# A change to a kernel

A Trainium2 kernel in Tile. Each change is traced through the code before it is run; then its result is given, and at the end why.

## The inputs

From the reference program:

~~~python
D_MODEL = 1024
BATCH = 1
SEQ = 512
DEPTH = 1
DEC_BATCH = 1
DEC_SEQ = 1024
PAST_LEN = 128
GRID_W = 64
HEAD_DIM = 64
A_HEADS = 8
A_KV_HEADS = 2
A_GROUP = A_HEADS // A_KV_HEADS
B_HEADS = 8
NA_ROWS_MAX = 8
NA_COLS = 16
Q_BLOCK = 128
D_FF = 4 * D_MODEL
ROPE_THETA = 10000.0
ALPHA = (2 * DEPTH) ** 0.25
BETA = (8 * DEPTH) ** -0.25
EPS = 1e-6
A_Q = A_HEADS * HEAD_DIM
A_KV = A_KV_HEADS * HEAD_DIM
B_W = B_HEADS * HEAD_DIM
N_IN = A_Q + 2 * A_KV + 3 * B_W + 2 * D_MODEL
SPLIT_POINTS = [A_Q, A_Q + A_KV, A_Q + 2 * A_KV, A_Q + 2 * A_KV + B_W,
                A_Q + 2 * A_KV + 2 * B_W, A_Q + 2 * A_KV + 3 * B_W,
                A_Q + 2 * A_KV + 3 * B_W + D_MODEL]
RPB_R = 2 * NA_ROWS_MAX - 1
RPB_C = 2 * NA_COLS - 1
kernel_name = "hybrid_gqa_natten_deepnorm_encoder"
_drawn_inputs = setup_inputs
def setup_inputs(seed: int = 0) -> dict:
    key = jax.random.key(seed)
    ks = jax.random.split(key, 20)
    f32 = jnp.float32
    nrm = lambda k, shape, s: jax.random.normal(k, shape, f32) * s
    return {
        "x_prompt": nrm(ks[0], (BATCH, SEQ, D_MODEL), 1.0),
        "x_sample": nrm(ks[1], (DEC_BATCH, DEC_SEQ, D_MODEL), 1.0),
        "c_prompt": nrm(ks[2], (BATCH, D_MODEL), 1.0),
        "c_sample": nrm(ks[3], (DEC_BATCH, D_MODEL), 1.0),
        "w_ada": nrm(ks[4], (DEPTH, D_MODEL, 6 * D_MODEL), 0.5 * D_MODEL ** -0.5),
        "b_ada": nrm(ks[5], (DEPTH, 6 * D_MODEL), 0.02),
        "w_in": nrm(ks[6], (DEPTH, D_MODEL, N_IN), D_MODEL ** -0.5),
        "q_norm_a": 1.0 + nrm(ks[7], (DEPTH, HEAD_DIM), 0.05),
        "k_norm_a": 1.0 + nrm(ks[8], (DEPTH, HEAD_DIM), 0.05),
        "rpb_b": nrm(ks[9], (DEPTH, B_HEADS, RPB_R, RPB_C), 0.1),
        "w_out_a": nrm(ks[10], (DEPTH, A_Q, D_MODEL), A_Q ** -0.5),
        "w_out_b": nrm(ks[11], (DEPTH, B_W, D_MODEL), B_W ** -0.5),
        "w_out": nrm(ks[12], (DEPTH, D_MODEL, D_MODEL), BETA * D_MODEL ** -0.5),
        "ln_mix_g": 1.0 + nrm(ks[13], (DEPTH, D_MODEL), 0.05),
        "ln_mix_b": nrm(ks[14], (DEPTH, D_MODEL), 0.02),
        "w_ff1": nrm(ks[15], (DEPTH, D_MODEL, D_FF), D_MODEL ** -0.5),
        "w_ff2": nrm(ks[16], (DEPTH, D_FF, D_MODEL), BETA * D_FF ** -0.5),
        "ln_ff_g": 1.0 + nrm(ks[17], (DEPTH, D_MODEL), 0.05),
        "ln_ff_b": nrm(ks[18], (DEPTH, D_MODEL), 0.02),
    }
def setup_inputs(seed=0):
    import zlib
    import numpy as np
    out = dict(_drawn_inputs(seed))
    spreads = {}
    factors = {'q_norm_a': 8.0, 'k_norm_a': 8.0, 'rpb_b': 8.0, 'ln_mix_b': 2.807, 'ln_ff_b': 2.909}
    for name, (base, spread) in spreads.items():
        noise = np.random.default_rng([zlib.crc32(name.encode()), seed]).standard_normal(out[name].shape)
        drawn = base * np.exp(spread * noise) if base else spread * noise
        out[name] = __import__('jax').numpy.asarray(drawn.astype(out[name].dtype))
    for name, factor in factors.items():
        out[name] = (out[name] * factor).astype(out[name].dtype)
    return out
~~~

## The kernel

This version passes the check below. Parts that the changes do not touch are left out, as marked.

~~~python
# ... lines 1 to 4 stand in the diff
from concourse import mybir
from concourse.masks import make_identity
from concourse._compat import with_exitstack
F32 = mybir.dt.float32
F32R = mybir.dt.float32r
BF16 = mybir.dt.bfloat16
AF = mybir.ActivationFunctionType
ALU = mybir.AluOpType
AX = mybir.AxisListType
P = 128
D = 1024
KT = D // P
CH = 512
TT = CH // P
GW = 64
HD = 64
FF = 4096
ALPHA = 2.0 ** 0.25
EPS = 1e-6
KC0 = (0, 8, 24, 32)
RPB_W = 1009
# ... lines 26 to 35 stand in the diff
        self.ctx, self.tc, self.nc, self.a = ctx, tc, tc.nc, a
    @staticmethod
    def weave(*gens):
        live = [[0.0, i, g] for i, g in enumerate(gens)]
        while live:
            e = min(live)
            try:
# ... lines 43 to 48 stand in the diff
        def rest():
            yield first
            yield from g
        return rest()
    @staticmethod
    def chain(*parts):
        total, done = float(sum(w for _, w in parts)), 0.0
        for g, w in parts:
            for x in g:
                yield (done + w * x) / total
            done += w
    def pool(self, name, side="left", bufs=1, **kw):
        st = ExitStack()
        p = st.enter_context(self.tc.tile_pool(name=name, bufs=bufs, side=side, reuse_waits="tile", **kw))
        return p, st
    def wunit(self, src, pool=None, tag="", bufs=4, gain=None, raws=None, engine=None):
# ... lines 65 to 68 left out
            raw = self.W.tile([P, D], F32, tag="wraw", name="wraw", bufs=3)
# ... lines 70 to 72 left out
        hi = (pool or self.W).tile([P, D], F32R, tag="whi" + tag, name="whi", bufs=bufs)
        lo = (pool or self.W).tile([P, D], F32R, tag="wlo" + tag, name="wlo", bufs=bufs)
        nc.scalar.activation(hi, raw, AF.Copy)
        (engine or nc.vector).tensor_tensor(lo, raw, hi, op=ALU.subtract)
        return hi, lo
    def stream(self, srcs, ahead=AHEAD, **kw):
        srcs, units = list(srcs), []
        for i in range(len(srcs)):
            while len(units) < min(i + 1 + ahead, len(srcs)):
                units.append(self.wunit(srcs[len(units)], **kw))
            yield units[i]
    def load_twice(self, dst, src):
        for h in range(2):
            self.nc.sync.dma_start(dst[h * 64:(h + 1) * 64].bitcast(F32), src)
    def mm3(self, out, l, r, start, stop):
        mm = self.nc.tensor.matmul
# ... lines 89 to 96 stand in the diff
    def rstd_steps(self, pool, out, var, scale, n):
        nc = self.nc
        ve = pool.tile([P, n], F32, tag="rs_v", name="rs_v", bufs=4)
        t = pool.tile([P, n], F32, tag="rs_t", name="rs_t", bufs=4)
        nc.vector.tensor_scalar(ve, var, scale, EPS, op0=ALU.mult, op1=ALU.add)
# ... lines 102 to 121 left out
            yield
    def ln_stats(self, pool, xts, tag):
        out = []
# ... lines 125 to 142 stand in the diff
        self.ctx.enter_context(_)
        C = self.C
        self.W, W_st = self.pool("wts")
        self.ctx.enter_context(W_st)
        self.dr = self.ctx.enter_context(tc.tile_pool(name="dr", bufs=1, space=bass.MemoryType.DRAM))
        self.ident = C.tile([P, P], F32, name="ident")
        make_identity(nc, self.ident)
# ... lines 150 to 178 left out
        ahead = sums(0)
# ... lines 180 to 206 left out
    def mod_rest(self, n0, n1):
        for nt in range(n0, n1):
            w = self.W.tile([P, D], F32, tag="wraw", name="wraw", bufs=3)
            self.nc.sync.dma_start(w, self.a["wada"][nt - 16])
            self.mod_column(nt, w, self.cpool)
            yield (nt + 1.0 - n0) / (n1 - n0)
# ... lines 213 to 229 left out
    def u_load(self, ch, pool, t):
        seq, t0 = ch
        xt = pool.tile([P, D], F32, tag="xt", name="xt", bufs=8)
        self.nc.sync.dma_start(xt, self.x[seq][t0 + t * P:t0 + (t + 1) * P, :])
        return xt
    def u_norm(self, xts, pool):
        ln = []
        for _ in self.ln_steps(pool, xts, "u", ln):
            yield
        mv, rs = ln
# ... lines 240 to 253 stand in the diff
        for j in range(nu):
            hi, lo = next(ws)
            hv = hi.rearrange("p (k n) -> p k n", n=n)
            lv = lo.rearrange("p (k n) -> p k n", n=n)
            for t in range(TT):
# ... lines 259 to 267 stand in the diff
        for c, U in enumerate(Us):
            for k in range(KT):
                self.mm3(ps[c], (hi[:, k * P:(k + 1) * P], lo[:, k * P:(k + 1) * P]), U[k], k == 0, k == KT - 1)
        return ps
    def stack(self, pool, src, dsts, scale=None, perm=False):
        nc = self.nc
        for j in range(2):
            t = pool.tile([P, CH], F32R, tag="stk", name="stk", bufs=3)
            a, b = (slice(0, 64), slice(64, 128)) if j == 0 else (slice(64, 128), slice(0, 64))
            s = src[a]
            if perm:
                s = s.rearrange("p (r b c) -> p b r c", b=4, c=16)
                v = t.rearrange("p (b r c) -> p b r c", b=4, c=16)
            else:
                v = t
            nc.scalar.activation(v[a], s, AF.Copy, scale=1.0 if scale is None else scale)
            if scale is None:
                nc.vector.tensor_tensor(v[b], s, v[a], op=ALU.subtract)
            else:
                nc.vector.scalar_tensor_tensor(v[b], s, scale, v[a], op0=ALU.mult, op1=ALU.subtract)
            nc.sync.dma_start(dsts[j], t.bitcast(F32))
    def rope_norm(self, pool, rq, rk):
        nc = self.nc
        rs, steps = [], []
        for xs, nh in ((rq, 8), (rk, 2)):
# ... lines 293 to 296 left out
                q = pool.tile([P, 512], F32, tag="rt", name="rt", bufs=2)[:, :nh * HD]
# ... lines 298 to 312 left out
        t2 = pool.tile([P, 512], F32, tag="rt", name="rt", bufs=2)[:, :n]
        cb = cg.unsqueeze(1).broadcast_to([P, nh, HD])
        sb = sg.unsqueeze(1).broadcast_to([P, nh, HD]).rearrange("p h (i two) -> p h i two", two=2)
# ... lines 316 to 322 left out
    def rope_tables(self, pool, t0):
# ... lines 324 to 328 left out
        for nm in ("q_norm", "k_norm"):
# ... lines 330 to 336 left out
            t = pool.tile([P, 2, TT, HD], F32, tag="t" + nm, name="rtab", bufs=1)
            for j in range(2):
                nc.gpsimd.tensor_tensor(t[:, j], cs[:, j], g[:, j].unsqueeze(1).broadcast_to([P, TT, HD]), op=ALU.mult)
# ... lines 340 to 362 stand in the diff
            nc.scalar.activation(r, ps[t], AF.Copy)
            rq.append(r)
        rk = []
# ... lines 366 to 374 stand in the diff
            rk.append(r)
            vh = pool.tile([P, 2, 2, HD], F32R, tag="vhl", name="vhl", bufs=2)
            pv = ps[t][:, 128:256].rearrange("p (k d) -> p k d", d=HD)
            nc.scalar.activation(vh[:, :, 0, :], pv, AF.Copy)
            nc.vector.tensor_tensor(vh[:, :, 1, :], pv, vh[:, :, 0, :], op=ALU.subtract)
            r = t0 + t * P
# ... lines 381 to 383 left out
        def q_rope(t):
            q2.append(self.rope(pool, rq[t], 8, rs[0][:, t * 8:t * 8 + 8], tq[:, 0, t], tq[:, 1, t]))
        def k_rope(t):
            k2.append(self.rope(pool, rk[t], 2, rs[1][:, t * 2:t * 2 + 2], tk[:, 0, t], tk[:, 1, t]))
        def q_stack(hp):
# ... lines 389 to 412 stand in the diff
        for t in range(TT):
            v = pool.tile([P, CH], F32, tag="vb", name="vb", bufs=2)
            nc.scalar.activation(v, ps[t], AF.Copy)
            r = t0 // GW + 2 * t
            for hp in range(4):
# ... lines 418 to 431 stand in the diff
        T = self.T[seq]
        s = self.scr[seq]
# ... lines 434 to 444 stand in the diff
                V = pool.tile([P, nk, P], F32R, tag="V", name="V", bufs=2)
                nc.sync.dma_start(V.bitcast(F32), s["va"][:, kv * P:(kv + 1) * P].rearrange("(k p) d -> p k d", p=P))
                KV[kv] = (K, V)
            if h not in Qs:
# ... lines 449 to 519 stand in the diff
        s = self.scr[seq]
        rows = T // GW
        nrt = rows // 8
        KR = 12 if nrt > 1 else 8
        ng, NK = KR // 4, KR * 32
        mask = pool.tile([P, nrt * 4, NK], BF16, name="mask")
        nc.gpsimd.dma_start(mask, a["mask%d" % seq])
        heads, vals = {}, {}
        def load(h):
            if h in heads:
                return heads[h]
            if h % 2 == 0:
                V = pool.tile([P, 4, rows // 4, P], F32, tag="V", name="V", bufs=2)
                src = s["vb"][h // 2]
                for i in range(4):
                    vr = V[i * 32:(i + 1) * 32]
                    for b in range(4):
                        c0 = i * GW + KC0[b]
                        nc.sync.dma_start(vr[:, b], src[c0:c0 + 32])
                vals[h // 2] = V
            Q = pool.tile([P, T], F32R, tag="Q", name="Q", bufs=2)
            nc.sync.dma_start(Q.bitcast(F32), s["qb"][h])
            K = []
            for r in range(2):
                k = pool.tile([P, T], F32R, tag=f"K{r}", name="K", bufs=2)
                o = 64 * (r if h % 2 == 0 else 1 - r)
                self.load_twice(k, s["kb"][h][o:o + 64, :])
                K.append(k.rearrange("p (r c) -> p r c", c=GW))
            heads[h] = (Q, K)
            return heads[h]
        def load_bias(h):
            W = pool.tile([P, RPB_W], F32, tag="Wb", name="Wb", bufs=3)
# ... lines 552 to 555 left out
        def bias(h, rt, b):
            W = tables[h]
            ro = 4 * rt - 8 * rt + 7
            f0 = 1471 - 64 * (ro + 4) - (KC0[b] - 16 * b + 15) - 16
            wm = pool.tile([P, NK], F32, tag="wm", name="wm", bufs=4)
            wv = bass.AP(tensor=W.tensor, offset=W.offset + f0, ap=[list(W.ap[0]), [-64, KR], [-1, 32]])
# ... lines 562 to 630 stand in the diff
        nc.vector.scalar_tensor_tensor(x, x, rs, b, op0=ALU.mult, op1=ALU.add)
    def out_merge(self, ch, pool, M):
        nc, a = self.nc, self.a
        seq, t0 = ch
        sl = slice(t0, t0 + CH)
        s = self.scr[seq]
        O = []
        for nm in ("oa", "ob"):
            for k in range(4):
                raw = self.W.tile([P, CH], F32, tag="wraw", name="wraw", bufs=3)
                nc.sync.dma_start(raw, s[nm][k * P:(k + 1) * P, sl])
                oh = pool.tile([P, CH], F32R, tag="oh", name="oh", bufs=8)
                ol = pool.tile([P, CH], F32R, tag="ol", name="ol", bufs=8)
                nc.scalar.activation(oh, raw, AF.Copy)
                nc.vector.tensor_tensor(ol, raw, oh, op=ALU.subtract)
                O.append((oh, ol))
        ws = self.primed(self.stream(a["wab"][n] for n in range(KT)))
        yield 0.0
        for n, (hi, lo) in enumerate(ws):
            ts = []
            for j in range(2):
# ... lines 652 to 658 stand in the diff
                    nc.scalar.activation(g, g, AF.Sigmoid)
                nc.vector.tensor_tensor(g, ps, g, op=ALU.mult)
                ts.append(g)
            nc.gpsimd.tensor_tensor(ts[0], ts[0], ts[1], op=ALU.add)
            mh = pool.tile([P, CH], F32R, tag="mh", name="mh", bufs=8)
            ml = pool.tile([P, CH], F32R, tag="ml", name="ml", bufs=8)
            nc.scalar.activation(mh, ts[0], AF.Copy)
            nc.vector.tensor_tensor(ml, ts[0], mh, op=ALU.subtract)
            M.append((mh, ml))
            yield (n + 1.0) / KT
    def out_mix(self, ch, M, R, pool, cst):
        nc, a = self.nc, self.a
        seq, t0 = ch
        g1 = cst.tile([P, D], F32, tag="g1", name="g1")
        nc.sync.dma_start(g1, self.grow[seq, 0].partition_broadcast(P))
        ws = self.primed(self.stream(a["wo"][i] for i in range(8)))
        yield
        R.extend(pool.tile([P, D], F32, tag="r", name="r", bufs=4) for _ in range(TT))
# ... lines 677 to 695 left out
        seq, t0 = ch
        s = self.scr[seq]
        sl = slice(t0, t0 + CH)
        ln = []
        for i, _ in enumerate(self.ln_steps(pool, R, "o", ln)):
# ... lines 701 to 707 left out
        for i, _ in enumerate(self.ln_steps(pool, R, "p", ln)):
# ... lines 709 to 713 left out
        for kt in range(KT):
# ... lines 715 to 718 left out
        seq, t0 = ch
        U = []
        for k in range(KT):
            raw = self.W.tile([P, CH], F32, tag="wraw", name="wraw", bufs=3)
            nc.sync.dma_start(raw, self.scr[seq]["u2"][k][:, t0:t0 + CH])
            uh = upool.tile([P, CH], F32R, tag="uh" + tag, name="uh", bufs=8)
            ul = upool.tile([P, CH], F32R, tag="ul" + tag, name="ul", bufs=8)
# ... lines 726 to 729 left out
    def ff(self, chs, Us, ws, pool, ypool, cst):
        nc, a = self.nc, self.a
        G = 4
        Y = None
        ng = FF // P // G
        steps, done = float(ng * (G + 1) * len(chs)), 0
# ... lines 736 to 743 left out
                        x1 = self.W.tile([P, D], F32, tag="wraw", name="wraw", bufs=3)
# ... lines 745 to 805 left out
        seq, t0 = ch
# ... lines 807 to 818 left out
    def scratch(self):
        self.scr = []
        for q in range(2):
            T = self.T[q]
            t = lambda nm, sh: self.dr.tile(sh, F32, name=f"{nm}{q}")
            self.scr.append(dict(
                qa=[t(f"qa{h}_", [P, T]) for h in range(8)], ka=[t(f"ka{h}_", [P, T]) for h in range(2)],
                va=t("va_", [T, 2 * P]), qb=[t(f"qb{h}_", [P, T]) for h in range(8)],
                kb=[t(f"kb{h}_", [P, T]) for h in range(8)], vb=[t(f"vb{h}_", [256, T // 256, P]) for h in range(4)],
                g=[t(f"g{i}_", [P, T]) for i in range(16)], oa=t("oa_", [512, T]), ob=t("ob_", [512, T]),
                x1=t("x1_", [T, D]), u2=[t(f"u2{i}_", [P, T]) for i in range(KT)]))
    def run(self):
# ... lines 831 to 833 left out
        self.T = (512, 1024)
        self.setup()
        self.scratch()
        pc = (0, 0)
        scs = [(1, 0), (1, 512)]
        def psum(name, **kw):
# ... lines 840 to 845 stand in the diff
                base = 0.0 if name == "g" else GQ[seq]
                for x in f(seq, tmp, psp):
# ... lines 848 to 854 stand in the diff
        xp, xS_st = self.pool("xt")
        tmp, st = self.pool("pPt")
# ... lines 857 to 863 stand in the diff
            next(first)
            if b >= 3 and b % 2:
                next(proj)
        self.weave(first)
        mp_st.close()
        def lead():
# ... lines 870 to 872 left out
            for i, _ in enumerate(self.u_norm(XS[0], xp)):
                yield 0.8 + 0.02 * i
        def sample_u():
            norm = self.u_norm(XS[1], xp)
            for kt in range(KT):
# ... lines 878 to 923 stand in the diff
        cst, cst_st = self.pool("oc")
        self.lnmg = cst.tile([P, D], F32, name="lnmg")
        self.lnmb = cst.tile([P, D], F32, name="lnmb")
        nc.sync.dma_start(self.lnmg, a["lnmg"].partition_broadcast(P))
        nc.sync.dma_start(self.lnmb, a["lnmb"].partition_broadcast(P))
        chs = [pc] + scs
        R = []
        mix = self.out_mix(pc, M, R, tmp, cst)
        next(mix)
        for i, c in enumerate(chs):
# ... lines 934 to 940 stand in the diff
            if ahead:
                mix = self.out_mix(chs[i + 1], M, R, tmp, cst)
                def merge():
                    for x in ahead:
# ... lines 945 to 951 left out
        hp, h_st = self.pool("fh", side="right")
        yp, y_st = self.pool("fy", side="right")
        late = {}
# ... lines 955 to 957 left out
        ws = self.stream(w1 + w1 + w1[-4:], pool=wp, tag="1", bufs=2, ahead=1)
# ... lines 959 to 967 left out
        US = [self.ff_load(scs[0], late["u"], "s"), self.ff_load(scs[1], upF, "p")]
# ... lines 969 to 983 left out
    nrt = rows // 8
    KR = 12 if nrt > 1 else 8
    m = np.full((P, nrt * 4, KR, 32), NEG, np.float32)
    for rt in range(nrt):
# ... lines 988 to 1039 left out
    got = r.results[0]
    return (got["out_y_prompt"][None], got["out_y_sample"][None])
~~~

## The check

Each version is built for the chip and then run in the instruction-level simulator with its race detector on. The run must end, and the outputs must be finite and agree with the reference within bounds. A version can fail by a data race, a semaphore race, a deadlock, NaN or inf, wrong values, a read of memory that it has not written, or a refusal by the build. The simulator fills memory that was never written with NaN and refuses most reads of bytes that still belong to an earlier tile. Tile gives a tile its slot at its first write; tiles of one tag take their slots in the order in which the code first writes them, while other ready work may be reordered; a deadlock over slots is found when the kernel is built. The race detector takes semaphore waits and drains, with what follows from them, as order. Queue order serves between TensorE's matmuls and transposes, except in the row-tile case below; on another engine it does not order a compute instruction's write after an earlier compute instruction's read, whatever the distance. It also counts as data races, when nothing orders them, two engines on one PSUM bank and 32-partition quadrant, reads included; two matmuls from different row tiles of one tiling mode into one bank and quadrant; and two Pool instructions in which different Q7 cores both read or both write the same 16 partitions, the cores being counted from each operand's start partition. A wait on an engine's compute instruction covers its earlier compute instructions. Most reads of SBUF or PSUM bytes last written under another tensor's name are refused, padding included.

## Change 1, to the kernel above

~~~diff
--- before.py
+++ after.py
@@ -1,4 +1,5 @@
 from contextlib import ExitStack
+from functools import partial
 import numpy as np
 import concourse.bass as bass
 import concourse.tile as tile
@@ -26,10 +27,11 @@
 NM = 26
 MK = 3
 LN = 0.35
-GL = 0.06
 AHEAD = 1
-GQ = (0.55, 0.55)
-AT = (1.1, 0.94)
+GQ = (0.55, 0.58)
+AT = (1.02, 0.96)
+LEAD = 0.04
+GAP = 8
 NEG = -1e30
 class Kern:
     def __init__(self, ctx, tc, a):
@@ -43,6 +45,18 @@
                 e[0] = next(e[2]) or 0.0
             except StopIteration:
                 live.remove(e)
+    @staticmethod
+    def share(g, total):
+        for i, _ in enumerate(g):
+            yield (i + 1.0) / total
+    @staticmethod
+    def coarse(g):
+        for x in g:
+            if x is not None:
+                yield x
+    def in_order(self, *gens):
+        with self.tc.manual_schedule(engines={mybir.EngineType.PE}):
+            self.weave(*gens)
     @staticmethod
     def primed(g):
         first = next(g)
@@ -89,8 +103,19 @@
         mm(out, l[0], r[0], start=start, stop=False)
         mm(out, l[0], r[1], start=False, stop=False)
         mm(out, l[1], r[0], start=False, stop=stop)
+    def mm3s(self, out, l, r, start, stop):
+        mm = self.nc.tensor.matmul
+        for i, (x, y) in enumerate(((l[0], r[0]), (l[0], r[1]), (l[1], r[0]))):
+            mm(out, x, y, start=start and i == 0, stop=stop and i == 2)
+            if self.small:
+                self.small.pop(0)()
+            yield
+    def drain(self):
+        while self.small:
+            self.small.pop(0)()
     def dps(self):
-        return self.psD.tile([P, CH], F32, tag="D", name="D")
+        self.nd += 1
+        return self.psD[self.nd % len(self.psD)].tile([P, CH], F32, tag="D", name="D")
     def rstd(self, pool, out, var, scale, n):
         for _ in self.rstd_steps(pool, out, var, scale, n):
             pass
@@ -125,18 +150,24 @@
         for _ in self.ln_steps(pool, xts, tag, out, len(xts)):
             pass
         return out
-    def mod_tile(self, pool, xns, s, sh0, sc0, kt, vector=False):
+    def mod_tile(self, *args, **kw):
+        for x in self.mod_steps(*args, **kw):
+            pass
+        return x
+    def mod_steps(self, pool, xns, s, sh0, sc0, kt, vector=False):
         nc = self.nc
         ps = self.dps()
         for t in range(TT):
             nc.tensor.transpose(ps[:, t * P:(t + 1) * P], xns[t][:, kt * P:(kt + 1) * P], self.ident)
+            if t < TT - 1:
+                yield
         u = pool.tile([P, CH], F32, tag="uf", name="uf", bufs=3)
         sc, sh = (self.modc[:, s, c + kt:c + kt + 1] for c in (sc0, sh0))
         if vector:
             nc.vector.tensor_scalar(u, ps, sc, sh, op0=ALU.mult, op1=ALU.add)
         else:
             nc.scalar.activation(u, ps, AF.Identity, scale=sc, bias=sh)
-        return u
+        yield u
     def setup(self):
         nc, tc, a = self.nc, self.tc, self.a
         self.C, _ = self.pool("const")
@@ -240,14 +271,20 @@
         for t in range(TT):
             self.nc.vector.tensor_scalar(xts[t], xts[t], mv[:, t, 0:1], rs[:, t:t + 1], op0=ALU.subtract, op1=ALU.mult)
             yield
-    def u_tile(self, seq, xns, pool, upool, U, kt):
-        nc = self.nc
-        u = self.mod_tile(pool, xns, seq, 0, 8, kt, seq == 0)
+    def u_tile(self, *args):
+        for _ in self.u_steps(*args):
+            pass
+    def u_steps(self, seq, xns, pool, upool, U, kt):
+        nc = self.nc
+        for u in self.mod_steps(pool, xns, seq, 0, 8, kt, seq == 0):
+            if u is None:
+                yield
         uh = upool.tile([P, CH], F32R, tag="uh", name="uh")
         ul = upool.tile([P, CH], F32R, tag="ul", name="ul")
         nc.scalar.activation(uh, u, AF.Copy)
         nc.vector.tensor_tensor(ul, u, uh, op=ALU.subtract)
         U.append((uh, ul))
+        yield
     def tokmajor(self, U, ws, kper, n, ps):
         ps.extend(self.dps() for _ in range(TT))
         nu = KT // kper
@@ -259,9 +296,15 @@
                 for i in range(kper):
                     k = j * kper + i
                     uh, ul = U[k]
-                    self.mm3(ps[t][:, :n], (uh[:, t * P:(t + 1) * P], ul[:, t * P:(t + 1) * P]),
-                             (hv[:, i, :], lv[:, i, :]), k == 0, k == KT - 1)
-            yield
+                    yield from self.mm3s(ps[t][:, :n], (uh[:, t * P:(t + 1) * P], ul[:, t * P:(t + 1) * P]),
+                                         (hv[:, i, :], lv[:, i, :]), k == 0, k == KT - 1)
+            yield j
+    def wstats(self, hi_lo, U, out):
+        hi, lo = hi_lo
+        ps = self.dps()
+        for k in range(KT):
+            yield from self.mm3s(ps, (hi[:, k * P:(k + 1) * P], lo[:, k * P:(k + 1) * P]), U[k], k == 0, k == KT - 1)
+        out.append(ps)
     def wstat(self, hi_lo, Us):
         hi, lo = hi_lo
         ps = [self.dps() for _ in Us]
@@ -340,23 +383,27 @@
             out.append(t)
         return out
     def pair_stack(self, pool, q2s, hp, dsts):
-        ps = self.dps()
-        for t in range(TT):
-            self.nc.tensor.transpose(ps[:, t * P:(t + 1) * P], q2s[t][:, hp * P:(hp + 1) * P], self.ident)
-        self.stack(pool, ps, dsts)
+        got = []
+        def turn(t):
+            if t == 0:
+                got.append(self.dps())
+            self.nc.tensor.transpose(got[0][:, t * P:(t + 1) * P], q2s[t][:, hp * P:(hp + 1) * P], self.ident)
+            if t == TT - 1:
+                self.stack(pool, got[0], dsts)
+        self.small.extend(partial(turn, t) for t in range(TT))
     def proj(self, ch, U, pool):
         nc, a = self.nc, self.a
         seq, t0 = ch
         sl = slice(t0, t0 + CH)
         s = self.scr[seq]
         ws = self.stream([a["wq"][i] for i in range(4)] + [a["wkv"][i] for i in range(2)]
-                         + [a["wst"][i] for i in range(8)] + [a["wvb"][i] for i in range(4)])
+                         + [a["wvb"][i] for i in range(4)] + [a["wst"][i] for i in range(8)])
         tq, tk = self.rope_tables(pool, t0)
         done = 0
         ps = []
-        for _ in self.tokmajor(U, ws, 2, 512, ps):
-            done += 1
-            yield done / 18.0
+        for x in self.tokmajor(U, ws, 2, 512, ps):
+            done += x is not None
+            yield x if x is None else done / 18.0
         rq = []
         for t in range(TT):
             r = pool.tile([P, 512], F32, tag="rq", name="rq", bufs=4)
@@ -366,9 +413,9 @@
         norm = self.rope_norm(pool, rq, rk)
         next(norm)
         ps = []
-        for _ in self.tokmajor(U, ws, 4, 256, ps):
-            done += 1
-            yield done / 18.0
+        for x in self.tokmajor(U, ws, 4, 256, ps):
+            done += x is not None
+            yield x if x is None else done / 18.0
         for t in range(TT):
             r = pool.tile([P, P], F32, tag="rk", name="rk", bufs=4)
             nc.scalar.activation(r, ps[t][:, 0:128], AF.Copy)
@@ -389,24 +436,17 @@
             self.pair_stack(pool, q2, hp, [s["qa"][2 * hp + j][:, sl] for j in range(2)])
         def k_stack(_):
             self.pair_stack(pool, k2, 0, [s["ka"][j][:, sl] for j in range(2)])
-        todo = {2: [(q_rope, 0)], 3: [(q_rope, 1), (k_rope, 0)], 4: [(q_rope, 2), (k_rope, 1)],
-                5: [(q_rope, 3), (k_rope, 2)], 6: [(k_rope, 3)],
-                7: [(q_stack, 0)], 8: [(q_stack, 1)], 9: [(q_stack, 2)], 10: [(q_stack, 3)], 11: [(k_stack, 0)]}
-        for i in range(8):
-            ps = self.wstat(next(ws), [U])[0]
-            if i < 4:
-                self.stack(pool, ps, [s["qb"][2 * i + j][:, sl] for j in range(2)], perm=True)
-            else:
-                self.stack(pool, ps, [s["kb"][2 * (i - 4) + j][:, sl] for j in range(2)], scale=0.125)
-            if i == 2:
+        todo = {2: [(q_rope, 0)], 3: [(q_rope, 1)], 4: [(q_rope, 2), (k_rope, 0)], 5: [(q_rope, 3), (k_rope, 1)],
+                6: [(k_rope, 2), (k_rope, 3)], 7: [(k_stack, 0), (q_stack, 0)], 8: [(q_stack, 1)], 9: [(q_stack, 2)],
+                10: [(q_stack, 3)]}
+        ps = []
+        for j in self.tokmajor(U, ws, 2, 512, ps):
+            if j is None:
+                yield
+                continue
+            if j == 2:
                 rs = next(norm)
-            for f, x in todo.get(i, ()):
-                f(x)
-            done += 1
-            yield done / 18.0
-        ps = []
-        for j, _ in enumerate(self.tokmajor(U, ws, 2, 512, ps)):
-            for f, x in todo.get(8 + j, ()):
+            for f, x in todo.get(j, ()):
                 f(x)
             done += 1
             yield done / 18.0
@@ -418,14 +458,30 @@
                 for i in range(2):
                     c0 = (r % 4 + i) * GW
                     nc.sync.dma_start(s["vb"][hp][c0:c0 + GW, r // 4], v[i * GW:(i + 1) * GW, hp * P:(hp + 1) * P])
+        for i in range(8):
+            ps = []
+            yield from self.wstats(next(ws), U, ps)
+            ps = ps[0]
+            if i < 4:
+                self.stack(pool, ps, [s["qb"][2 * i + j][:, sl] for j in range(2)], perm=True)
+            else:
+                self.stack(pool, ps, [s["kb"][2 * (i - 4) + j][:, sl] for j in range(2)], scale=0.125)
+            for f, x in todo.get(4 + i, ()):
+                f(x)
+            done += 1
+            yield done / 18.0
+        self.drain()
     def gates(self, chs, Us, pool, func):
         nc, a = self.nc, self.a
         for i, w in enumerate(self.stream(a["wst"][8 + i] for i in range(16))):
-            ps = self.wstat(w, Us)
-            for (seq, t0), p in zip(chs, ps):
+            for (seq, t0), U in zip(chs, Us):
+                ps = []
+                yield from self.wstats(w, U, ps)
                 g = pool.tile([P, CH], F32, tag="gst", name="gst", bufs=2)
-                nc.scalar.activation(g, p, func)
+                nc.scalar.activation(g, ps[0], func)
                 nc.sync.dma_start(self.scr[seq]["g"][i][:, t0:t0 + CH], g)
+                for _ in range(GAP if len(self.psD) == 1 else 0):
+                    yield
             yield (i + 1) / 16.0
     def gqa(self, seq, pool, psp):
         nc = self.nc
@@ -434,11 +490,12 @@
         nh, nk = T // CH, T // P
         blocks = [(kv, h, qc) for kv in range(2) for h in range(4 * kv, 4 * kv + 4) for qc in range(nh)]
         KV, Qs = {}, {}
+        LAG, DEPTH = (1, 2) if nh > 1 else (0, 1)
         def load(kv, h):
             if kv is not None and kv not in KV:
                 K = []
                 for r in range(2):
-                    k = pool.tile([P, T], F32R, tag=f"K{r}", name="K", bufs=1)
+                    k = pool.tile([P, T], F32R, tag=f"K{r}", name="K", bufs=2)
                     o = 64 * (r if kv == 0 else 1 - r)
                     self.load_twice(k, s["ka"][kv][o:o + 64, :])
                     K.append(k)
@@ -449,71 +506,105 @@
                 Q = pool.tile([P, T], F32R, tag="Q", name="Q", bufs=2)
                 nc.sync.dma_start(Q.bitcast(F32), s["qa"][h])
                 Qs[h] = Q
-            return KV[kv][0] if kv is not None else None, Qs[h]
-        def softmax(blk, qt):
+        def scores(blk, qt):
             kv, h, qc = blk
-            K, Q = load(kv, h)
-            S = psp.tile([P, T], F32, tag="S", name="S", bufs=2 if nh == 1 else 1)
+            K, Q = KV[kv][0], Qs[h]
+            got = []
             q = Q[:, qc * CH + qt * P:qc * CH + (qt + 1) * P]
-            for k in range(nh):
-                for r in range(2):
-                    nc.tensor.matmul(S[:, k * CH:(k + 1) * CH], q, K[r][:, k * CH:(k + 1) * CH],
-                                     start=r == 0, stop=r == 1)
-            m = pool.tile([P, 1], F32, tag="m", name="m", bufs=4)
-            nc.vector.tensor_reduce(m, S[:, :T], axis=AX.X, op=ALU.max, negate=True)
-            p = pool.tile([P, T], F32, tag="P", name="P", bufs=8 if nh > 1 else 7)
-            z = pool.tile([P, 1], F32, tag="z", name="z", bufs=4)
-            nc.scalar.activation(p, S[:, :T], AF.Exp, bias=m, scale=1.0, accum_out=z)
-            nc.vector.reciprocal(z, z)
-            if qt % 2:
-                nc.vector.tensor_scalar(p, p, z, None, op0=ALU.mult)
-            else:
-                nc.scalar.activation(p, p, AF.Copy, scale=z)
-            return p
-        def values(blk, Ps, acc, k):
+            def product(k, r):
+                if not got:
+                    got.append(psp.tile([P, T], F32, tag="S", name="S", bufs=2))
+                nc.tensor.matmul(got[0][:, k * CH:(k + 1) * CH], q, K[r][:, k * CH:(k + 1) * CH],
+                                 start=r == 0, stop=r == 1)
+            def softmax():
+                S = got[0]
+                m = pool.tile([P, 1], F32, tag="m", name="m", bufs=4)
+                nc.vector.tensor_reduce(m, S[:, :T], axis=AX.X, op=ALU.max, negate=True)
+                p = pool.tile([P, T], F32, tag="P", name="P", bufs=8 + LAG)
+                z = pool.tile([P, 1], F32, tag="z", name="z", bufs=4)
+                nc.scalar.activation(p, S[:, :T], AF.Exp, bias=m, scale=1.0, accum_out=z)
+                nc.vector.reciprocal(z, z)
+                if qt % 2:
+                    nc.vector.tensor_scalar(p, p, z, None, op0=ALU.mult)
+                else:
+                    nc.scalar.activation(p, p, AF.Copy, scale=z)
+                Ps[blk].append(p)
+            return [partial(product, k, r) for k in range(nh) for r in range(2)], softmax
+        def turns(blk, k):
+            got = []
+            def turn(qt):
+                if not got:
+                    got.append(psp.tile([P, CH], F32, tag="T", name="T", bufs=1 if nh == 1 else 2))
+                nc.tensor.transpose(got[0][:, qt * P:(qt + 1) * P], Ps[blk][qt][:, k * P:(k + 1) * P], self.ident)
+            def split():
+                tp = got[0]
+                ph = pool.tile([P, CH], F32R, tag="ph", name="ph", bufs=2 + DEPTH)
+                pl = pool.tile([P, CH], F32R, tag="pl", name="pl", bufs=2 + DEPTH)
+                nc.scalar.activation(ph, tp, AF.Copy)
+                nc.vector.tensor_tensor(pl, tp, ph, op=ALU.subtract)
+                pend.append((blk, k, ph, pl))
+            return [partial(turn, qt) for qt in range(TT)], split
+        def products():
+            blk, k, ph, pl = pend.pop(0)
             V = KV[blk[0]][1]
-            tp = psp.tile([P, CH], F32, tag="T", name="T", bufs=1 if nh == 1 else 2)
-            for qt in range(TT):
-                nc.tensor.transpose(tp[:, qt * P:(qt + 1) * P], Ps[qt][:, k * P:(k + 1) * P], self.ident)
-            ph = pool.tile([P, CH], F32R, tag="ph", name="ph", bufs=3)
-            pl = pool.tile([P, CH], F32R, tag="pl", name="pl", bufs=3)
-            nc.scalar.activation(ph, tp, AF.Copy)
-            nc.vector.tensor_tensor(pl, tp, ph, op=ALU.subtract)
-            flush()
-            pend.append((acc, V, k, ph, pl))
-        pend = []
-        def flush():
-            if pend:
-                acc, V, k, ph, pl = pend.pop()
-                nc.tensor.matmul(acc, V[:, k, :], ph, start=k == 0, stop=False)
-                nc.tensor.matmul(acc, V[:, k, :], pl, start=False, stop=k == nk - 1)
-        def finish(blk, acc):
-            flush()
+            def product(i, p):
+                if k == 0 and i == 0:
+                    acc[blk] = psp.tile([P, CH], F32, tag="A", name="A", bufs=1)
+                nc.tensor.matmul(acc[blk], V[:, k, :], p, start=k == 0 and i == 0, stop=k == nk - 1 and i == 1)
+            return [partial(product, 0, ph), partial(product, 1, pl)], (blk if k == nk - 1 else None)
+        def finish(blk):
             kv, h, qc = blk
+            a = acc.pop(blk)
             t = pool.tile([64, CH], F32, tag="ot", name="ot", bufs=1)
-            nc.scalar.activation(t, acc[64:128], AF.Copy)
+            nc.scalar.activation(t, a[64:128], AF.Copy)
             o = pool.tile([64, CH], F32, tag="o", name="o", bufs=2)
-            nc.vector.tensor_tensor(o, acc[0:64], t, op=ALU.add)
+            nc.vector.tensor_tensor(o, a[0:64], t, op=ALU.add)
             nc.sync.dma_start(s["oa"][h * 64:(h + 1) * 64, qc * CH:(qc + 1) * CH], o)
+        Ps, acc, pend = {b: [] for b in blocks}, {}, []
         load(*blocks[0][:2])
-        yield GL
-        prev = None
-        n = float(len(blocks) + 1)
-        for i, blk in enumerate(blocks + [None]):
-            acc = psp.tile([P, CH], F32, tag="A", name="A", bufs=1) if prev else None
-            Ps = []
-            for qt in range(TT):
-                if blk:
-                    Ps.append(softmax(blk, qt))
-                    if qt == 1 and i + nh < len(blocks):
-                        load(None, blocks[i + nh][1])
-                if prev:
-                    for k in range(qt * nk // TT, (qt + 1) * nk // TT):
-                        values(prev[0], prev[1], acc, k)
-                yield (i + (qt + 1) / TT) / n
-            if prev:
-                finish(prev[0], acc)
-            prev = (blk, Ps) if blk else None
+        yield LEAD
+        kq = nk // TT
+        first = [(b, qt) for b in blocks for qt in range(TT)]
+        second = [None] * (TT + LAG) + [(b, k) for b in blocks for k in range(nk)]
+        second[:TT + LAG] = [None] * (kq * (TT + LAG))
+        steps = len(second) // kq + 1
+        for i in range(steps):
+            bigs, softmax = [], None
+            if i < len(first):
+                blk, qt = first[i]
+                if qt == 1:
+                    n = i // TT
+                    if n + 1 < len(blocks):
+                        load(blocks[n + 1][0], blocks[n + 1][1])
+                    if n + nh < len(blocks):
+                        load(None, blocks[n + nh][1])
+                bigs, softmax = scores(blk, qt)
+            for j in range(kq):
+                small, split = [], None
+                if kq * i + j < len(second) and second[kq * i + j]:
+                    small, split = turns(*second[kq * i + j])
+                big, end = bigs[j * 2:j * 2 + 2], None
+                if pend and (len(pend) >= DEPTH or not small):
+                    b, end = products()
+                    big = big + b
+                for n in range(max(len(small), len(big))):
+                    for x in (small, big):
+                        if n < len(x):
+                            x[n]()
+                    yield LEAD + (1.0 - LEAD) * (i + (j + (n + 1.0) / TT) / kq) / (steps + 1)
+                if split:
+                    split()
+                if end:
+                    finish(end)
+            if softmax:
+                softmax()
+        while pend:
+            big, end = products()
+            for x in big:
+                x()
+                yield 1.0
+            if end:
+                finish(end)
     def na(self, seq, pool, psp):
         nc, a = self.nc, self.a
         T = self.T[seq]
@@ -562,69 +653,82 @@
             nc.gpsimd.tensor_tensor(wm.rearrange("p (r c) -> p r c", c=32), wv,
                                     mask[:, rt * 4 + b, :].rearrange("p (r c) -> p r c", c=32), op=ALU.add)
             biases[h, rt, b] = wm
-        def softmax(h, rt, b):
+        def scores(h, rt, b):
             Q, K = load(h)
             kr0 = 4 * rt
             wm = biases.pop((h, rt, b))
-            S = psp.tile([P, NK], F32, tag="S", name="S", bufs=2)
+            got = []
             q = Q[:, rt * CH + b * P:rt * CH + (b + 1) * P]
-            for r in range(2):
-                nc.tensor.matmul(S, q, K[r][:, kr0:kr0 + KR, KC0[b]:KC0[b] + 32], start=r == 0, stop=r == 1)
-            sb = pool.tile([P, NK], F32, tag="sb", name="sb", bufs=2)
-            m = pool.tile([P, 1], F32, tag="m", name="m", bufs=4)
-            nc.vector.tensor_tensor_reduce(sb, S, wm, 1.0, -3e38, ALU.add, ALU.max, accum_out=m)
-            nc.vector.tensor_scalar(m, m, -1.0, None, op0=ALU.mult)
-            p = pool.tile([P, NK], F32, tag="P", name="P", bufs=3)
-            z = pool.tile([P, 1], F32, tag="z", name="z", bufs=4)
-            nc.scalar.activation(p, sb, AF.Exp, bias=m, scale=1.0, accum_out=z)
-            nc.vector.reciprocal(z, z)
-            nc.vector.tensor_scalar(p, p, z, None, op0=ALU.mult)
-            return p
-        def values(h, rt, b, p, acc):
-            V = vals[h // 2]
-            tp = psp.tile([P, NK], F32, tag="T", name="T", bufs=2 if nrt > 1 else 1)
-            for g in range(ng):
-                nc.tensor.transpose(tp[:, g * P:(g + 1) * P], p[:, g * P:(g + 1) * P], self.ident)
-            pt = pool.tile([P, NK], F32, tag="pt", name="pt", bufs=2)
-            nc.scalar.activation(pt, tp, AF.Copy)
-            return lambda: weigh(h, rt, b, V, pt, acc)
-        def weigh(h, rt, b, V, pt, acc):
-            for g in range(ng):
-                nc.tensor.matmul(acc[0:64, b * P:(b + 1) * P], V[:, b, rt + g, (h % 2) * 64:(h % 2) * 64 + 64],
-                                 pt[:, g * P:(g + 1) * P], start=g == 0, stop=g == ng - 1)
+            def product(r):
+                if not got:
+                    got.append(psp.tile([P, NK], F32, tag="S", name="S", bufs=2))
+                nc.tensor.matmul(got[0], q, K[r][:, kr0:kr0 + KR, KC0[b]:KC0[b] + 32], start=r == 0, stop=r == 1)
+            def softmax():
+                sb = pool.tile([P, NK], F32, tag="sb", name="sb", bufs=2)
+                m = pool.tile([P, 1], F32, tag="m", name="m", bufs=4)
+                nc.vector.tensor_tensor_reduce(sb, got[0], wm, 1.0, -3e38, ALU.add, ALU.max, accum_out=m)
+                nc.vector.tensor_scalar(m, m, -1.0, None, op0=ALU.mult)
+                p = pool.tile([P, NK], F32, tag="P", name="P", bufs=4)
+                z = pool.tile([P, 1], F32, tag="z", name="z", bufs=4)
+                nc.scalar.activation(p, sb, AF.Exp, bias=m, scale=1.0, accum_out=z)
+                nc.vector.reciprocal(z, z)
+                nc.vector.tensor_scalar(p, p, z, None, op0=ALU.mult)
+                return p
+            return [partial(product, r) for r in range(2)], softmax
+        def turns(p):
+            got = []
+            def turn(g):
+                if not got:
+                    got.append(psp.tile([P, NK], F32, tag="T", name="T", bufs=2 if nrt > 1 else 1))
+                nc.tensor.transpose(got[0][:, g * P:(g + 1) * P], p[:, g * P:(g + 1) * P], self.ident)
+            def copy():
+                pt = pool.tile([P, NK], F32, tag="pt", name="pt", bufs=3)
+                nc.scalar.activation(pt, got[0], AF.Copy)
+                return pt
+            return [partial(turn, g) for g in range(ng)], copy
+        def weigh(h, rt, b, pt, g):
+            if b == 0 and g == 0:
+                acc[h, rt] = psp.tile([P, CH], F32, tag="A", name="A", bufs=1)
+            nc.tensor.matmul(acc[h, rt][0:64, b * P:(b + 1) * P],
+                             vals[h // 2][:, b, rt + g, (h % 2) * 64:(h % 2) * 64 + 64],
+                             pt[:, g * P:(g + 1) * P], start=g == 0, stop=g == ng - 1)
         def finish(h, rt, acc):
             o = pool.tile([64, CH], F32, tag="o", name="o", bufs=2)
             nc.vector.tensor_copy(o.rearrange("p (r b c) -> p b r c", b=4, c=16),
                                   acc[0:64].rearrange("p (b r c) -> p b r c", b=4, c=16))
             nc.sync.dma_start(s["ob"][h * 64:(h + 1) * 64, rt * CH:(rt + 1) * CH], o)
         items = [(h, rt, b) for h in range(8) for rt in range(nrt) for b in range(4)]
-        acc, pend, late = None, [], None
+        acc, ps, pts = {}, [], []
         load_bias(0)
         load(0)
         load_bias(1)
         for it in items[:3]:
             bias(*it)
-        for i, it in enumerate(items + [None, None]):
-            if i + 3 < len(items):
+        yield LEAD
+        n = len(items)
+        for i in range(n + 3):
+            if i + 3 < n:
                 bias(*items[i + 3])
-            if i + 4 * nrt < len(items) and i % (4 * nrt) == 0:
+            if i + 4 * nrt < n and i % (4 * nrt) == 0:
                 load(items[i + 4 * nrt][0])
-            if i + 8 * nrt < len(items) and i % (4 * nrt) == 0:
+            if i + 8 * nrt < n and i % (4 * nrt) == 0:
                 load_bias(items[i + 8 * nrt][0])
-            if it:
-                pend.append((it, softmax(*it)))
-            nxt = None
-            if pend and (len(pend) > 1 or not it):
-                blk, p = pend.pop(0)
-                if blk[2] == 0:
-                    acc = psp.tile([P, CH], F32, tag="A", name="A", bufs=1)
-                nxt = (blk, acc, values(*blk, p, acc))
-            if late:
-                late[2]()
-                if late[0][2] == 3:
-                    finish(late[0][0], late[0][1], late[1])
-            late = nxt
-            yield (i + 1.0) / (len(items) + 2)
+            big, softmax = scores(*items[i]) if i < n else ([], None)
+            small, copy = turns(ps.pop(0)) if 2 <= i < n + 2 else ([], None)
+            if i >= 3:
+                it, pt = items[i - 3], pts.pop(0)
+                big = big + [partial(weigh, *it, pt, g) for g in range(ng)]
+            for j in range(max(len(big), len(small))):
+                for x in (big, small):
+                    if j < len(x):
+                        x[j]()
+                if softmax and j == 1:
+                    ps.append(softmax())
+                if copy and j == ng - 1:
+                    pts.append(copy())
+                yield LEAD + (1.0 - LEAD) * (i + (j + 1.0) / (2 + ng)) / (n + 3)
+            if i >= 3 and it[2] == 3:
+                finish(it[0], it[1], acc.pop(it[:2]))
     def affine(self, x, mu, rs, g, b):
         nc = self.nc
         nc.vector.scalar_tensor_tensor(x, x, mu, g, op0=ALU.subtract, op1=ALU.mult)
@@ -652,7 +756,8 @@
                 ps = self.dps()
                 for k in range(4):
                     kk = 4 * j + k
-                    self.mm3(ps, (hi[:, kk * P:(kk + 1) * P], lo[:, kk * P:(kk + 1) * P]), O[kk], k == 0, k == 3)
+                    yield from self.mm3s(ps, (hi[:, kk * P:(kk + 1) * P], lo[:, kk * P:(kk + 1) * P]), O[kk],
+                                         k == 0, k == 3)
                 g = pool.tile([P, CH], F32, tag="og", name="og", bufs=4)
                 nc.sync.dma_start(g, s["g"][8 * j + n][:, sl])
                 if seq:
@@ -840,6 +945,7 @@
             st = ExitStack()
             return st.enter_context(tc.tile_pool(name=name, space=bass.MemoryType.PSUM, reuse_waits="tile", **kw)), st
         def attention(seq):
+            more = None
             for name, f, w in (("g", self.gqa, GQ[seq]), ("n", self.na, 1.0 - GQ[seq])):
                 tmp, st = self.pool(name + str(seq))
                 psp, pst = psum("ps" + name + str(seq), bufs=1)
@@ -848,7 +954,14 @@
                     yield AT[seq] * (base + w * x)
                 pst.close()
                 st.close()
-        self.psD, psD_st = psum("psD", bufs=8)
+                if seq and name == "g":
+                    p, more = psum("psDn", bufs=2)
+                    self.psD = self.psD + [p, p]
+            if more:
+                self.psD = self.psD[:1]
+                more.close()
+        p, psD_st = psum("psD", bufs=8)
+        self.psD, self.nd, self.small = [p], 0, []
         upP, uP_st = self.pool("uP", bufs=8)
         UP = []
         self.mod_pool()
@@ -857,7 +970,7 @@
         mp, mp_st = self.pool("mod", side="right")
         XP, XS = [self.u_load(pc, xp, t) for t in range(TT)], [[], []]
         first = self.mod_first(mp, XP, upP, UP)
-        proj = self.proj(pc, UP, tmp)
+        proj = self.coarse(self.proj(pc, UP, tmp))
         next(first)
         self.weave(self.u_norm(XP, xp))
         for b in range(KT):
@@ -878,46 +991,49 @@
                 if kt < TT:
                     XS[1].append(self.u_load(scs[1], xp, kt))
                 next(norm)
-                self.u_tile(1, XS[0], tmp, upS, US[0], kt)
-                yield 0.0625 * (kt + 1)
+                yield from self.u_steps(1, XS[0], tmp, upS, US[0], kt)
             for kt in range(KT):
-                self.u_tile(1, XS[1], tmp, upS, US[1], kt)
-                yield 0.5 + 0.0625 * (kt + 1)
+                yield from self.u_steps(1, XS[1], tmp, upS, US[1], kt)
         self.weave(proj, self.mod_rest(16, NM), lead())
         st.close()
         upS, uS_st = self.pool("uS", side="right", bufs=16)
         US = [[], []]
         tmp, st = self.pool("uSt", side="right")
         tmg, stg = self.pool("gaP")
-        self.weave(sample_u(), self.gates([pc], [UP], tmg, AF.Sigmoid), self.mod_rest(NM, 48))
+        self.in_order(self.share(sample_u(), 64), self.share(self.gates([pc], [UP], tmg, AF.Sigmoid), 400),
+                      self.mod_rest(NM, 48))
         stg.close()
         xS_st.close()
         self.csb_st.close()
         uP_st.close()
         st.close()
         psD_st.close()
-        self.psD, psD_st = psum("psD4", bufs=4)
+        p, psD_st = psum("psD4", bufs=4)
+        self.psD = [p]
         tmp, st = self.pool("pSt", side="right")
         def finish():
-            yield 0.2
             self.mod_finish(tmp)
-        self.weave(attention(0), self.chain(*[(self.proj(c, U, tmp), 1) for c, U in zip(scs, US)]), finish())
+            yield 1.0
+        both = [(self.share(self.proj(c, U, tmp), 488), 1) for c, U in zip(scs, US)]
+        self.in_order(attention(0), self.chain(both[0], (finish(), 0.01), both[1]))
         st.close()
         psD_st.close()
-        self.psD, psD_st = psum("psD3", bufs=3)
+        p, psD_st = psum("psD1", bufs=1)
+        self.psD = [p]
         tmp, st = self.pool("gaS", side="right")
         M, om = [], {}
         def fill():
-            for x in self.gates(scs, US, tmp, AF.Copy):
+            for x in self.share(self.gates(scs, US, tmp, AF.Copy), 768 + 16):
                 yield 0.8 * x
             st.close()
             uS_st.close()
             om["pool"], om["st"] = self.pool("om", side="right")
-            for x in self.out_merge(pc, om["pool"], M):
+            for x in self.share(self.out_merge(pc, om["pool"], M), 200):
                 yield 0.8 + 0.2 * x
-        self.weave(attention(1), fill())
+        self.in_order(attention(1), fill())
         psD_st.close()
-        self.psD, psD_st = psum("psD8", bufs=8)
+        p, psD_st = psum("psD8", bufs=8)
+        self.psD = [p]
         upF, uF_st = self.pool("uF")
         wp, w_st = self.pool("fw")
         tmp, st = self.pool("or")
@@ -934,7 +1050,7 @@
             M, ahead = [], None
             for k, _ in enumerate(mix):
                 if k == MK and i + 1 < len(chs):
-                    ahead = self.out_merge(chs[i + 1], om["pool"], M)
+                    ahead = self.coarse(self.out_merge(chs[i + 1], om["pool"], M))
                     next(ahead)
             norm = self.out_norm(c, R, tmp)
             R = []
~~~

### Trace

**Step 1, inventory.**
- Constants: `GL` goes. `GQ`, `AT`, `LEAD` and `GAP` set weave keys.
- `share`, `coarse` and `in_order` are new; the last fixes the PE order.
- `mm3s` yields per matmul and pops one closure from `self.small`. `dps` picks a pool from a list by `nd`.
- `mod_steps`, `u_steps`, `tokmajor` and `wstats` become fine-grained.
- `pair_stack` is deferred. `proj` moves `wvb` before `wst`.
- `gates` goes chunk by chunk with gaps.
- `gqa`: tags K (2), P (8+LAG), ph/pl (2+DEPTH), S (2), T, A.
- `na`: P (4), pt (3), three-step lag.
- `run`: PSUM pools psD, psD4, psD1, psDn, psD8.

**Step 2, generator values.** `mod_steps` yields None three times, then `yield u`. `mod_tile` returns the last x, the tile. In `u_steps` the loop variable ends as that tile. `tokmajor` yields None per matmul and j per unit; j=0 is tested with `is None`, so it counts. `coarse(proj)` then gives the old unit steps: b=3, 5, 7 consume units 0, 1, 2, needing U[0..5], present by then. `out_merge` under `coarse` yields 0.0 first, which is not None.

**Step 3, proj order.** The stream list and the consumers agree: 4 wq, 2 wkv, 4 wvb, 8 wst. `rs = next(norm)` runs at j==2 before `todo[2]`. q_rope runs at 2, 3, 4, 5; k_rope at 4, 5, 6, 6. The stacks start at 7, so q2 and k2 hold four entries.

**Step 4, does a deferred transpose need a fifth D slot?** `tokmajor` holds four D tiles, all of psD4. A `turn(0)` popped there once all four are written would call `dps` and deadlock. The first closures are queued at todo 7, which is wst unit 3, after every tokmajor. Eight closures go in; unit 4 has 24 matmuls and empties them. Todo 10 is unit 6, emptied in unit 7, then `self.drain()`. At most wstats' D and the turn's D are live. `small` is empty when the next proj begins, so no deadlock there.

**Step 5, PSUM banks.** gqa 0: S 2, T 1, A 1, psD4 4: 8. gqa 1: S is 4 KiB, two banks, times 2 is 4; T 2, A 1, psD1 1: 8. na 0: 2+1+1+4 = 8. na 1: NK=384, S 2, T 2, A 1, psD1 1, psDn 2: 8. Pools open and close as a stack: psDn opens after the g pools close and closes after the n pools.

**Step 6, gqa loops.** Sequence 1: kq=2, LAG=1. P index 4b is written at the end of step 4b; block b's turns run in steps 4b+5 to 4b+8. Index 4b+9 takes slot 4b at the end of step 4b+9, after the last turn; nine slots suffice. Sequence 0: turns in 4b+4 to 4b+7, index 4b+8 reuses slot 4b; eight suffice. `second` has 10+128 entries, `steps` is 70, and the tail goes through `while pend`. `pend` holds at most two, ph has four slots. A: block b's k=7 product calls `finish` before the next k=0 asks for A. S: step i takes slot i-2, whose softmax is already emitted. K and V have two slots for two kv. Q: h2 is loaded in block n=2, qt 1; h0 last served block n=1.

S, T and A groups interleave on PE but sit in separate banks. The Trainium skill's rule that `first_mm` clears a whole bank's bits in the written quadrants therefore harms no neighbour. The two k halves of a large S are in two banks.

**Step 7, na loops.** i=0, 1: scores only. i=2: `turns(ps.pop(0))` takes item 0. i=3: item 0's pt, made at i=2, is weighed. i=n+2=66: only the weighing of item 63. Softmax comes at j==1 after both products, the copy at j==ng-1. wm: items i to i+3, four slots. V of pair 2 loads at the start of h=3; pair 0's last weighing was three steps into h=2. A: `finish` at the end of step i precedes the next b==0 weighing. The arguments `(*it, pt, g)` match `weigh`.

**Step 8, space in g1, a close sum.** K 16384, V 8192, Q 8192, P 36864, ph/pl 16384, ot 2048, o 4096, m/z about 256: 92416. uS 65536, wraw 12288, whi/wlo 32768, gst 4096. Sum 207104 of about 212,800. About 5,700 bytes remain for constants; the ident takes 512, the rest of the constants are left out. It seems to fit. The om pool (73728) could overflow if opened in g1. The gates by then: fill key 0.557 means about 546 yields at 65 per weight, 8 weights of 16. It opens in n1, whose pool is about 83 KiB.

**Step 9, psDn closed while a D tile is in use?** Attention's last key: x=66.6/67=0.994; with LEAD 0.9943; 0.58+0.42·0.9943=0.9976; times 0.96 is 0.9577. Fill advances until 0.8+0.2·i/200 exceeds it, at 158 yields (0.958). After the first yield come 25 per n, so the 158th is n=6, j=0, after the seventh of twelve matmuls. `more.close()` runs there. If that ps came from psDn (two calls of three), five matmuls and its DVE read are traced after its pool closed. The exact `nd` depends on unseen dps calls.

Does anything take those banks in between? The n PSUM pool is already closed and psD8 opens only after the weave ends, so no tile lands there while the sum is live. The bytes stay right. Whether the builder rejects a use after close is not printed. A tile's release is described as depending on all its accessors, which would include late ones and order psD8's reuse. This remains a risk of H or B.

**Step 10, GAP and shares.** `len(self.psD) == 1` is also true with the pool psD, so gates for pc makes 528 yields against 400. Keys above 1 only reorder the weave. Gates on scs may reach about 0.94 before out_merge restarts at 0.8; keys may fall without harm. psD1 with one slot: the next dps follows the activation already emitted, so PE waits but no cycle forms.

**Step 11, mod_finish.** It now runs between the two sample projections, when no D tile is held, after `mod_rest` and before `grow` is read.

**Step 12, weighing.** Slots, banks, groups and indices close. The riskiest access is the out_merge accumulation crossing `more.close()`. It is closed, as far as printed lines go, by psD8 being opened only after `self.in_order(attention(1), fill())`. Next comes the space margin in g1. The forecast is a pass, with real doubt on the closed pool.

Verdict before the run: it passes the check (chance of passing: 62 in 100).

### Result

The version passed the check.

## Why change 1 passed

A near version deadlocked:

~~~text
DeadlockException: Deadlock detected!
Tile D_3991 (needed by I-3992, InstMatmult from kernel.py::390) is waiting for a slot of tag 'D' (without tag= or offset=, a tile's tag is its name) of pool 'psD4' (bufs=4); all of that tag's slots are held by D_3910, D_3911, D_3912, D_3913.
Tile whi_4303 (needed by I-4305, InstActivation from kernel.py::89) is waiting for a slot of tag 'whi' (without tag= or offset=, a tile's tag is its name) of pool 'wts' (bufs=4); all of that tag's slots are held by whi_3916, whi_3986, whi_4077, whi_4297.
[cut]
~~~

From that version to this one (the hunks that bear on the fault; one other is left out):

~~~diff
--- before.py
+++ after.py
@@ -398,5 +398,5 @@
         s = self.scr[seq]
         ws = self.stream([a["wq"][i] for i in range(4)] + [a["wkv"][i] for i in range(2)]
-                         + [a["wst"][i] for i in range(8)] + [a["wvb"][i] for i in range(4)])
+                         + [a["wvb"][i] for i in range(4)] + [a["wst"][i] for i in range(8)])
         tq, tk = self.rope_tables(pool, t0)
         done = 0
@@ -437,7 +437,26 @@
         def k_stack(_):
             self.pair_stack(pool, k2, 0, [s["ka"][j][:, sl] for j in range(2)])
-        todo = {2: [(q_rope, 0)], 3: [(q_rope, 1), (k_rope, 0)], 4: [(q_rope, 2), (k_rope, 1)],
-                5: [(q_rope, 3), (k_rope, 2)], 6: [(k_rope, 3)],
-                7: [(q_stack, 0)], 8: [(q_stack, 1)], 9: [(q_stack, 2)], 10: [(q_stack, 3)], 11: [(k_stack, 0)]}
+        todo = {2: [(q_rope, 0)], 3: [(q_rope, 1)], 4: [(q_rope, 2), (k_rope, 0)], 5: [(q_rope, 3), (k_rope, 1)],
+                6: [(k_rope, 2), (k_rope, 3)], 7: [(k_stack, 0), (q_stack, 0)], 8: [(q_stack, 1)], 9: [(q_stack, 2)],
+                10: [(q_stack, 3)]}
+        ps = []
+        for j in self.tokmajor(U, ws, 2, 512, ps):
+            if j is None:
+                yield
+                continue
+            if j == 2:
+                rs = next(norm)
+            for f, x in todo.get(j, ()):
+                f(x)
+            done += 1
+            yield done / 18.0
+        for t in range(TT):
+            v = pool.tile([P, CH], F32, tag="vb", name="vb", bufs=2)
+            nc.scalar.activation(v, ps[t], AF.Copy)
+            r = t0 // GW + 2 * t
+            for hp in range(4):
+                for i in range(2):
+                    c0 = (r % 4 + i) * GW
+                    nc.sync.dma_start(s["vb"][hp][c0:c0 + GW, r // 4], v[i * GW:(i + 1) * GW, hp * P:(hp + 1) * P])
         for i in range(8):
             ps = []
@@ -448,28 +467,9 @@
             else:
                 self.stack(pool, ps, [s["kb"][2 * (i - 4) + j][:, sl] for j in range(2)], scale=0.125)
-            if i == 2:
-                rs = next(norm)
-            for f, x in todo.get(i, ()):
-                f(x)
-            done += 1
-            yield done / 18.0
-        ps = []
-        for j in self.tokmajor(U, ws, 2, 512, ps):
-            if j is None:
-                yield
-                continue
-            for f, x in todo.get(8 + j, ()):
+            for f, x in todo.get(4 + i, ()):
                 f(x)
             done += 1
             yield done / 18.0
         self.drain()
-        for t in range(TT):
-            v = pool.tile([P, CH], F32, tag="vb", name="vb", bufs=2)
-            nc.scalar.activation(v, ps[t], AF.Copy)
-            r = t0 // GW + 2 * t
-            for hp in range(4):
-                for i in range(2):
-                    c0 = (r % 4 + i) * GW
-                    nc.sync.dma_start(s["vb"][hp][c0:c0 + GW, r // 4], v[i * GW:(i + 1) * GW, hp * P:(hp + 1) * P])
     def gates(self, chs, Us, pool, func):
         nc, a = self.nc, self.a
~~~

The tight place is psD4, whose tag `D` has four slots. `tokmajor` takes four tiles with `ps.extend(self.dps() for _ in range(TT))` and keeps all four until its last unit, while `mm3s` pops `self.small` after every matmul. A popped `turn(0)` asks for another `D`.

In this version `wvb` runs before `wst`. The first stacks sit at `7: [(k_stack, 0), (q_stack, 0)]`, reached through `todo.get(4 + i, ())` at i = 3. From there only `wstats` holds an accumulator. The closures empty in the next unit's 24 matmuls. The last ones, queued at i = 6, empty in unit 7, so `self.drain()` finds none left.

The near version ran `wvb` last and queued stacks through `todo.get(8 + j, ())`. Its q_stack 0 closures could still pop while only the first tokmajor tile had been written. Those queued after unit j = 0 popped with all four accumulators held. The message fits: D_3910 to D_3913 hold every slot, and D_3991 is wanted by a matmult at kernel.py::390, which counts, from the printed hunk header, to the transpose in `turn`. The `whi` wait is likely a consequence. The slot rule comes from the message and Tile's behaviour. Whether moving `mod_finish` was also needed is not run separately.

On a chip. No chip run of this version is shown, and a pass in the simulator leaves that open.

The trace in hindsight. The forecast was right, and step 4 decided it: a closure popped inside `tokmajor` would want a fifth `D`, and the new order prevents that. Step 12 ranked the psDn crossing higher, though the near version failed on step 4's hazard.

Step 8 is false in "whose pool is about 83 KiB": mask, V, Q, K, Wb, wm, sb, P, pt, o, m and z add to about 83,600 bytes, near 82 KiB. Its g1 sum recounts to 207104.

Step 6 is false in "the tail goes through `while pend`". With 138 entries and `kq` = 2, step 69 has no turns left, so the test `not small` pops both remaining entries of `pend` inside the main loop. In sequence 0, step 36 pops the single one, so `while pend` has nothing to do in either sequence. The slot counts do not change.

Step 8's margin rested on left-out constants, and step 9's `nd` on unseen `dps` calls. The pass settles that the space sufficed and that the builder accepts the schedule around `more.close()`; it does not show which pool held that accumulator.

To carry over. When PE work is deferred into closures popped between other matmuls and the PE order is fixed, as by `in_order` here, count at every possible pop the PSUM tiles of that tag already held by the surrounding accumulation, and confirm one slot is left for the closure's tile.
